# A change to a kernel

A Trainium2 kernel in raw Bass. Each change is traced through the code before it is run; then its result is given, and at the end why.

## The inputs

From the reference program:

~~~python
D_MODEL = 1024
BATCH = 1
SEQ = 256
DEPTH = 2
D_FF = 2816
GDN_HEADS = 8
GDN_DK = 128
GDN_DV = 128
CONV_K = 4
CHUNK = 64
MLA_HEADS = 8
Q_LORA = 384
KV_LORA = 256
QK_NOPE = 128
QK_ROPE = 64
V_HEAD = 128
ROPE_THETA = 10000.0
Q_BLOCK = 128
EPS = 1e-6
N_MOD = 9
GDN_QK = GDN_HEADS * GDN_DK
GDN_V = GDN_HEADS * GDN_DV
GDN_CONV_C = 2 * GDN_QK + GDN_V
MLA_QK = QK_NOPE + QK_ROPE
IN_SIZES = (GDN_CONV_C, GDN_V, GDN_HEADS, GDN_HEADS, Q_LORA, KV_LORA, QK_ROPE, D_MODEL, D_MODEL)
N_IN = GDN_CONV_C + GDN_V + 2 * GDN_HEADS + Q_LORA + KV_LORA + QK_ROPE + 2 * D_MODEL
MEM_LEN = 256
RMS_EPS = 1e-6
NEG_INF = -1e30
FOX_HEAD_DIM = 64
FOX_HEADS = (D_MODEL // 2) // FOX_HEAD_DIM
DIFF_QK_DIM = 64
DIFF_V_DIM = 2 * DIFF_QK_DIM
DIFF_HEADS = (D_MODEL // 2) // DIFF_V_DIM
ATTN_IN_WIDTH = 3 * FOX_HEADS * FOX_HEAD_DIM + FOX_HEADS + DIFF_HEADS * (4 * DIFF_QK_DIM + DIFF_V_DIM)
MLSTM_HEADS = 4
MLSTM_V_DIM = D_MODEL // MLSTM_HEADS
MLSTM_QK_DIM = MLSTM_V_DIM // 2
def setup_inputs(seed=0):
    out = dict(first_inputs(seed))
    for name, value in second_inputs(seed + 1).items():
        if name != "x":
            out[name + "_2"] = value
    return out
def setup_inputs(seed=0):
    import zlib
    import numpy as np
    out = dict(_drawn_inputs(seed))
    spreads = {}
    factors = {'mla_q_lat_gain': 7.07,
     'mla_kv_lat_gain': 3.098,
     'mla_q_norm': 7.186,
     'mla_k_norm': 7.267,
     'mix_norm_2': 4.035,
     'xattn_norm_2': 8.0,
     'mem_norm_2': 8.0,
     'ffn_norm_2': 4.45,
     'diff_lq2_2': 4.779,
     'diff_lk2_2': 8.0,
     'diff_subln_2': 7.915,
     'mlstm_b_i_2': 8.0,
     'mlstm_head_norm_2': 8.0,
     'ffn_conv_b_2': 4.237,
     'final_norm_2': 2.812}
    for name, (base, spread) in spreads.items():
        noise = np.random.default_rng([zlib.crc32(name.encode()), seed]).standard_normal(out[name].shape)
        drawn = base * np.exp(spread * noise) if base else spread * noise
        out[name] = __import__('jax').numpy.asarray(drawn.astype(out[name].dtype))
    for name, factor in factors.items():
        out[name] = (out[name] * factor).astype(out[name].dtype)
    return out
~~~

## The kernel

This version passes the check below. Parts that the changes do not touch are left out, as marked.

~~~python
from contextlib import ExitStack
import math
import numpy as np
import concourse.bass as bass
from concourse import mybir
F32 = mybir.dt.float32
I32 = mybir.dt.int32
ALU = mybir.AluOpType
ACT = mybir.ActivationFunctionType
AXX = mybir.AxisListType.X
P = 128
T = 256
D = 1024
KD = D // P
DEPTH = 2
DFF = 2816
NF = DFF // P
EPS = 1e-6
RING = 5
AHEAD = 3
TPS = 16
NEG = -1e30
GH = 8
MH = 8
FH = 8
# ... lines 26 to 34 stand in the diff
FILL_DIFF = (16, 16, 16, 0, 0, 0)
FILL_MLSTM = (22, 22, 22, 22, 22, 18)
XSCALE = 1.0 / 16
LAMBDA_INIT = 0.8 - 0.6 * math.exp(0.0)
SLABS_1 = 33 + 17 + 3 + 8 + 4 + 3 + 2 + 4 + 4 + 33
SLABS_2 = 2 * (9 + 4 + 4 + 16 + 33)
SLABS = DEPTH * SLABS_1 + SLABS_2
# ... lines 42 to 57 left out
_CS = dict(c=8, fox_bf=1, subln=1, mconv=32, b_i=1, b_f=1, head=8, final=8,
           lq1=64, lk1=64, lq2=64, lk2=64)
_CK = dict(ones=128, ident=128, cmask=512, bmask=512, upper=128, levels=7 * 128, rot=128, half=256,
           freq=1)
def filled(point):
    n = 0
    for name, tiles in MIX_FILL.items():
        n += tiles
# ... lines 66 to 73 stand in the diff
        out[name] = (at, at + n)
        at += n
    return out, at
C1, N1 = columns(_C1)
C2, N2 = columns(_C2)
CS, NS = columns(_CS)
CK, NK = columns(_CK)
EVENTS = ("slab_used", "bank_free", "products_for_dve", "products_for_act", "operands_of_dve", "operands_of_act",
# ... lines 82 to 84 left out
        self.seen = {n: 0 for n in EVENTS}
    def value(self, name, more=0):
        return self.seen[name] + more
    def next(self, name, n=1):
        self.seen[name] += n
        return self.seen[name]
def build(nc, wstream, astream, crow, xT, memT, pos, par1, par2, pars, const, outT):
    ctx = ExitStack()
    with ctx:
# ... lines 94 to 97 left out
        ring = sb("ring", [P, RING, TPS * P])
        x = sb("x", [P, KD, T])
        h = sb("h", [P, KD, T])
        sq = sb("sq", [P, KD, T])
# ... lines 102 to 114 left out
        small = sb("small", [P, 256])
        epsc = sb("epsc", [P, 2])
# ... lines 117 to 119 left out
        psum = ctx.enter_context(nc.psum_tensor("psum", [P, 8, 512], F32))
# ... lines 121 to 123 left out
        ones, ident, upper, rot = K("ones"), K("ident"), K("upper"), K("rot")
        level = [kst[:, CK["levels"][0] + P * s:CK["levels"][0] + P * (s + 1)] for s in range(7)]
        half = [kst[:, CK["half"][0] + P * s:CK["half"][0] + P * (s + 1)] for s in range(2)]
        now = [0]
        def C(name, j=0, n=1):
            a = C1[name][0] + j
            return p1[:, now[0], a:a + n]
        def L2(layer, name, j=0):
            a = C2[name][0] + j
            return p2[:, layer, a:a + 1]
        def S(name, j=0):
            a = CS[name][0] + j
            return psm[:, a:a + 1]
        def area(at, *shape):
            n = int(np.prod(shape))
            v = arena[:, at:at + n]
            if len(shape) == 1:
                return v
            names = "abcd"[:len(shape)]
            kw = {m: s for m, s in zip(names, shape)}
            return v.rearrange(f"p ({' '.join(names)}) -> p {' '.join(names)}", **kw)
# ... lines 145 to 151 left out
        qkv = area(0, 24, T)
        zg = area(6144, 8, T)
        gates = area(8192, 16, T)
        lat = area(12288, 6, T)
        ba = area(13824, 2, T)
        TMP = 14336
# ... lines 158 to 164 left out
        DT = area(TMP + 6144, 8, P)
        vtok = area(TMP + 7168, 8, P)
        vn = area(TMP + 8192, 8, P)
        RB = area(TMP + 9216, 4, P)
        ktok = area(TMP + 9728, 4, P)
        SB = area(TMP + 10240, 4, P)
        qe = area(TMP + 10752, 4, P)
        eg = area(TMP + 11264, 4, P)
        raw = area(8192, RAWS, 2, T + 3)
        rows4 = area(TMP + 7168, 4, 2 * T)
        sql = area(TMP + 6144, 5, T)
# ... lines 176 to 184 stand in the diff
        kr = area(TMP + 5120, T)
        LB = area(TMP + 6144, 2, 2, 2, T)
        PT = area(TMP + 8192, 2, 2, T)
        qa = area(0, 8, T)
# ... lines 189 to 198 left out
        sqm = area(TMP, KD, T)
        stdm, msm = area(TMP + 2048, T), area(TMP + 2048 + T, T)
        xq, xk = area(4096, 8, T), area(TMP + 4096, 8, T)
        xvm = area(2048, 2, 1024)
        GC, BC, NEG_EG = 0, 16, 32
        MX, NM, SM, RC = 64, 72, 80, 88
# ... lines 205 to 210 stand in the diff
        bank_free = sem("bank_free")
        products_for_dve = sem("products_for_dve")
        products_for_act = sem("products_for_act")
        operands_of_dve = sem("operands_of_dve")
        inputs_for_act = sem("inputs_for_act")
        operands_of_act = sem("operands_of_act")
        functions_for_dve = sem("functions_for_dve")
        sems = dict(operands_of_act=operands_of_act, functions_for_dve=functions_for_dve, operands_of_dve=operands_of_dve, inputs_for_act=inputs_for_act)
# ... lines 219 to 229 left out
        fill_moved = sem("fill_moved")
        branch_moved = sem("branch_moved")
        roots_read = sem("roots_read")
# ... lines 233 to 242 left out
        def col(at, b, n=1):
            return small[:, at + b:at + b + n]
# ... lines 245 to 341 left out
        def _(pe):
# ... lines 343 to 348 left out
            def fresh():
                pe.wait_ge(bank_free, cnt.value("bank_free"))
            def linear(nt, kt, rhs, event=None, tps=TPS, burst=False, after={}):
                fresh()
                left = nt * kt
                t = 0
                job = 0
                for n in range(nt):
                    if n % 2 == 0:
                        if job >= 3 and not burst:
                            pe.wait_ge(bank_free, cnt.value("bank_free", job - 2))
                        job += 1
                    out = psum[:, (job - 1) % 4, (n % 2) * T:(n % 2 + 1) * T]
                    for k in range(kt):
                        if event and n == 0:
                            pe.wait_ge(sems[event], cnt.next(event))
                        if t == 0:
                            slab_wait(at[0])
                        mm = pe.matmul(out, lhsT=tile_at(at[0] % RING, t), rhs=rhs(k), start=k == 0,
                                       stop=k == kt - 1)
                        t += 1
                        left -= 1
                        if t == tps or left == 0:
                            mm.then_inc(slab_used, 1)
                            at[0] += 1
                            t = 0
                    if n in after:
                        after[n]()
                cnt.seen["bank_free"] += job
# ... lines 378 to 522 left out
            def memory_filler():
                first, base = at[0], 8 * (at[0] > DEPTH * SLABS_1 + SLABS_2 // 2)
                done = [0]
                at[0] += 8
                def fill(kind, tiles):
                    for f in range(done[0], done[0] + tiles):
                        job, a, k = f // TPS, f // KD % 2, f % KD
                        slot = (first + job) % RING
                        if f % TPS == 0:
                            slab_wait(first + job)
                            if f == 0:
                                pe.wait_ge(operands_of_act, cnt.next("operands_of_act"))
                            if job >= 1 and (kind == "diff" or job >= 2):
                                pe.wait_ge(memory_moved, base + (job if kind == "diff" else job - 1))
                        w = tile_at(slot, f % TPS) if job < 4 else memg[:, k, a * P:(a + 1) * P]
                        v = memg[:, k] if job < 4 else ring[:, slot, k * T:(k + 1) * T]
                        mm = pe.matmul(psum[:, memory_bank(kind, job), a * T:(a + 1) * T], lhsT=w, rhs=v,
                                       start=k == 0, stop=k == KD - 1)
                        if f % TPS == TPS - 1:
                            mm.then_inc(slab_used, 1)
                    done[0] += tiles
                    if kind == "fox" and done[0] == sum(FILL_FOX):
                        pe.wait_ge(memory_moved, base + done[0] // TPS)
                return fill
            def sum_heads(n512, src, first=0):
                for b in range(n512):
                    mm = pe.matmul(psum[:, first + b], lhsT=ones, rhs=src[:, 2 * b:2 * b + 2].rearrange("p a t -> p (a t)"),
                                   start=True, stop=True)
                mm.then_inc(products_for_act, 1)
            def attention(kind, fill=None, tiles=()):
                units = heads_plan(kind)
                n = len(units)
                for i in range(n + 2):
# ... lines 556 to 565 left out
                    if 0 <= i - 1 < n:
# ... lines 567 to 574 left out
                        mm.then_inc(products_for_act, 1)
# ... lines 576 to 597 left out
            def mixer_filler(layer):
                done = [0]
                base = 16 * layer
                def fill(point):
                    for f in range(done[0], filled(point)):
                        job, n, k = f // TPS, f // KD % 2, f % KD
                        i = fill_slab(layer, job)
                        if f % TPS == 0:
                            slab_wait(i)
# ... lines 607 to 613 stand in the diff
                            mm.then_inc(slab_used, 1)
                    done[0] = filled(point)
                return fill
            def branch_filler(layer):
# ... lines 618 to 620 left out
                def fill(kind, tiles):
                    for f in range(done[0], done[0] + tiles):
                        job, n, k = f // TPS, f // KD % 2, f % KD
                        if f % TPS == 0:
                            slab_wait(first + job)
                            if job >= 2:
                                pe.wait_ge(branch_moved, 4 * layer + job - 1)
                        mm = pe.matmul(psum[:, 1 + 2 * (job % 2), n * T:(n + 1) * T],
                                       lhsT=tile_at((first + job) % RING, f % TPS), rhs=go[:, k], start=k == 0,
                                       stop=k == KD - 1)
                        if f % TPS == TPS - 1:
                            mm.then_inc(slab_used, 1)
                    done[0] += tiles
# ... lines 634 to 661 left out
            def inverse(g, fill):
# ... lines 663 to 678 left out
                for s in range(1, 7):
                    for a in range(2):
                        if s > 1 or a == 0:
                            pe.wait_ge(operands_of_dve, cnt.next("operands_of_dve"))
                        four(0, a, EBS[s % 2], TI).then_inc(products_for_act, 1)
# ... lines 684 to 693 left out
            def delta_rule(layer, fill):
                fill("keys")
                pe.wait_ge(operands_of_dve, cnt.next("operands_of_dve"))
# ... lines 697 to 703 stand in the diff
                        pe.wait_ge(operands_of_dve, cnt.next("operands_of_dve"))
                    keys_by_keys(g)
                    fill(f"decay{g}")
                    inverse(g, fill)
                    pe.wait_ge(silu_done, 12 * layer + 12)
                    for u in range(8):
                        j, c = u // 2, u % 2
                        pe.transpose(psum[:, u // 4, u % 4 * P:(u % 4 + 1) * P],
                                     qkv[:, 16 + 4 * g + j, c * P:(c + 1) * P], ident)
# ... lines 713 to 718 stand in the diff
                                       start=True, stop=True)
                    mm.then_inc(products_for_dve, 1)
                    fill(f"u0{g}")
# ... lines 722 to 745 left out
                            mm = pe.matmul(out, lhsT=SB[:, j], rhs=qe[:, j], start=False, stop=True)
                    mm.then_inc(products_for_dve, 1)
            def mla(layer, fill):
# ... lines 749 to 760 stand in the diff
                    for k in range(2):
                        mm = pe.matmul(psum[:, j], lhsT=lat[:, 3 + k, t * P:(t + 1) * P],
# ... lines 763 to 787 stand in the diff
                linear(8, KD, lambda k: h2[:, k], event="operands_of_dve", after={1: norm})
                fresh()
                attention("mem")
                linear(8, KD, lambda k: h[:, k])
# ... lines 792 to 795 left out
            for layer in range(DEPTH):
# ... lines 797 to 804 left out
                down()
                norm()
                freed[layer] = cnt.value("bank_free")
# ... lines 808 to 814 stand in the diff
                linear(8, KD, lambda k: gates[:, 8 + k])
                norm()
                if layer == 0:
# ... lines 818 to 821 left out
            assert at[0] == DEPTH * SLABS_1, at[0]
# ... lines 823 to 831 left out
            fill = memory_filler()
# ... lines 833 to 855 left out
            mm.then_inc(products_for_act, 1)
# ... lines 857 to 861 left out
        def _(act):
            cnt = Count()
            E = nc.scalar.activation
            def log_and_exp():
                nc.scalar.preload_act_table_set("natural_log_exp_and_others")
            def norm(kt, shift=None, dst=None, squared=False, std=std[:]):
                log_and_exp()
                if squared:
                    for k in range(0, kt, 2):
                        act.wait_ge(inputs_for_act, cnt.next("inputs_for_act"))
                        E(sq[:, k:k + 2], x[:, k:k + 2], ACT.Square).then_inc(
                            operands_of_act if k == kt - 2 else functions_for_dve, 1)
                act.wait_ge(norm_summed, cnt.next("norm_summed"))
                E(std, psum[:, 7, 0:T], ACT.Ln, bias=epsc[:, 0:1], scale=1.0 / (kt * P)).then_inc(functions_for_dve, 1)
                act.drain()
                E(std, std, ACT.Exp, scale=-0.5).then_inc(functions_for_dve, 1)
# ... lines 878 to 881 left out
            def memory_gain(layer):
                a = C2["mem"][0]
                for k in range(KD):
                    last = E(memg[:, k], memx[:, k], ACT.Identity, scale=p2[:, layer, a + k:a + k + 1])
                last.then_inc(operands_of_act, 1)
            def memory_evacuator(layer):
                first = DEPTH * SLABS_1 + layer * (SLABS_2 // 2) + 9 + 4
                done = [0]
                def evacuate(kind, tiles):
                    before = done[0] // TPS
                    done[0] += tiles
                    for job in range(before, done[0] // TPS):
# ... lines 894 to 896 left out
                        dst = xk[:, n:n + 2] if job < 4 else xvm[:, :, n * P:n * P + T]
                        E(dst, bank, ACT.Identity).then_inc(memory_moved, 1)
                return evacuate
            def roots(nb, scale, dst, squares=None, first=0):
                squares = rs8b if squares is None else squares
                log_and_exp()
                act.wait_ge(products_for_act, cnt.next("products_for_act"))
                E(dst, psum[:, first:first + nb, :], ACT.Ln, bias=epsc[:, 0:1], scale=scale)
                E(ms8.rearrange("p (b a) t -> p b (a t)", a=2)[:, 0:nb], psum[:, first:first + nb, :], ACT.Identity,
                  bias=epsc[:, 0:1], scale=scale).then_inc(roots_read, 1)
                act.drain()
                E(dst, dst, ACT.Exp, scale=-0.5)
                act.drain()
                E(squares[:, 0:nb], dst, ACT.Square).then_inc(functions_for_dve, 1)
# ... lines 911 to 929 left out
            def mixer(layer):
                base = layer * SLABS_1
# ... lines 932 to 943 left out
                def move(point):
                    for job in range(moved[0], filled(point) // TPS):
                        act.wait_ge(slab_used, fill_slab(layer, job) + 1)
                        b = pair(6 + job % 2)
                        n = 2 * (job % 4)
                        if job < 4:
                            E(raw_of(8 + job), b, ACT.Identity).then_inc(fill_moved, 1)
                        elif job < 8:
                            E(zg[:, n:n + 2], b, ACT.Silu).then_inc(fill_moved, 1)
                        else:
                            E(gates[:, 2 * job - 16:2 * job - 14], b, ACT.Sigmoid).then_inc(fill_moved, 1)
                    moved[0] = filled(point) // TPS
                b = used(0)
                E(ba[:, 0], b[:, 0], ACT.Identity)
                E(ba[:, 1], b[:, 1], ACT.Identity, bias=C("dt")).then_inc(bank_free, 1)
                act.drain()
                E(sp, ba[:, 1], ACT.Abs)
                act.drain()
                E(sp, sp, ACT.Exp, scale=-1.0)
                act.drain()
                E(sp, sp, ACT.Ln, bias=1.0)
                E(ba[:, 0], ba[:, 0], ACT.Sigmoid)
                for j in range(1, 4):
                    E(lat[:, 2 * j - 2:2 * j], used(j), ACT.Identity).then_inc(bank_free, 1)
                act.drain().then_inc(functions_for_dve, 1)
# ... lines 969 to 973 left out
                E(stdk, psum[:, 6, 0:T], ACT.Ln, bias=epsc[:, 0:1], scale=1.0 / (2 * P)).then_inc(functions_for_dve, 1)
                act.drain()
                E(stdq, stdq, ACT.Exp, scale=-0.5)
                E(stdk, stdk, ACT.Exp, scale=-0.5).then_inc(functions_for_dve, 1)
# ... lines 978 to 991 left out
                for g in range(2):
                    act.wait_ge(inputs_for_act, cnt.next("inputs_for_act"))
                    E(DT, DT, ACT.Exp)
                    E(eg, rows4[:, :, P:T], ACT.Exp).then_inc(functions_for_dve, 1)
# ... lines 996 to 999 left out
                    for s in range(1, 7):
                        for a in range(2):
                            act.wait_ge(products_for_act, cnt.next("products_for_act"))
                            E(XB[:, 4 * a:4 * a + 4].rearrange("p a t -> p (a t)"), psum[:, a], ACT.Identity
                              ).then_inc(operands_of_act, 1)
                        if f"level{g}{s}" in MIX_FILL:
                            move(f"level{g}{s}")
                        if g == 0 and s in (2, 3):
                            silu(8 + s)
# ... lines 1009 to 1024 stand in the diff
            def attention(kind, evacuate=None, tiles=()):
                units = heads_plan(kind)
                n = len(units)
                for i in range(n + 2):
                    if i < n:
                        b = i % 2
                        act.wait_ge(inputs_for_act, cnt.next("inputs_for_act"))
                        for m in range(len(units[i]["maps"])):
                            for t in range(2):
                                src = LB[:, b, m, t]
                                if kind == "mem":
                                    src = psum[:, b * 2, t * T:(t + 1) * T]
                                last = E(LB[:, b, m, t], src, ACT.Exp, bias=col(NM, b * 4 + m * 2 + t),
                                         scale=XSCALE if kind == "mem" else 1.0,
                                         **({} if kind == "mlstm" else
                                            dict(accum_out=col(SM, b * 4 + m * 2 + t))))
                        if kind == "mlstm":
                            last = E(col(EM, b * 2, 2), col(EM, b * 2, 2), ACT.Exp)
                        last.then_inc(functions_for_dve, 1)
                    if evacuate:
                        evacuate(kind, tiles[i])
                    if 0 <= i - 1 < n:
                        act.wait_ge(products_for_act, cnt.next("products_for_act"))
# ... lines 1048 to 1055 left out
            def softplus_tail(v, w):
                act.wait_ge(inputs_for_act, cnt.next("inputs_for_act"))
                E(w, v, ACT.Abs)
                act.drain()
                E(w, w, ACT.Exp, scale=-1.0)
                act.drain()
                E(w, w, ACT.Ln, bias=1.0).then_inc(functions_for_dve, 1)
            def conv_silu(n):
                for s in range(n):
                    act.wait_ge(inputs_for_act, cnt.next("inputs_for_act"))
                    E(qkv[:, 2 * s:2 * s + 2], qkv[:, 2 * s:2 * s + 2], ACT.Silu
                      ).then_inc(functions_for_dve, 1)
            def gelu_gates(layer):
                a = C2["cb"][0]
                for s in range(NF):
                    act.wait_ge(inputs_for_act, cnt.next("inputs_for_act"))
# ... lines 1072 to 1118 left out
        def _(dve):
            cnt = Count()
            V = nc.vector
# ... lines 1122 to 1126 left out
            def inverse_root(r=None, m=None, rr=None, events=1):
                r = std[:] if r is None else r
                m = ms[:] if m is None else m
                if events:
                    dve.wait_ge(functions_for_dve, cnt.next("functions_for_dve", events))
                if rr is None:
                    TT(m, m, r, ALU.mult)
                    D()
                    rr = r
                STT(out=m, in0=m, scalar=-0.5, in1=rr, op0=ALU.mult, op1=ALU.mult)
                D()
                STT(out=r, in0=m, scalar=1.5, in1=r, op0=ALU.add, op1=ALU.mult)
                D()
# ... lines 1140 to 1151 left out
                           op1=ALU.mult).then_inc(sems["inputs_for_act" if shifted else "operands_of_dve"], 1)
# ... lines 1153 to 1169 left out
            def jobs(nt, kt, tps=TPS, per=2):
                for j in range((nt + per - 1) // per):
                    n = min(per, nt - per * j)
                    last = (per * j + n) * kt - 1
                    dve.wait_ge(slab_used, cnt.value("slab_used", last // tps + 1))
                    yield per * j, n, psum[:, j % 4, 0:n * T].rearrange("p (a t) -> p a t", a=n)
                cnt.seen["slab_used"] += (nt * kt + tps - 1) // tps
            def copy_out(nt, kt, dst, tps=TPS):
                for n0, n, b in jobs(nt, kt, tps):
                    V.tensor_copy(dst(n0, n), b).then_inc(bank_free, 1)
# ... lines 1180 to 1357 left out
            def conv_taps(dst, src, taps):
# ... lines 1359 to 1362 left out
                for j in range(1, nt):
                    D()
                    for a in range(2):
                        last = STT(out=dst[a], in0=src[:, a, first + j:first + j + T], scalar=taps[j](a),
                                   in1=dst[a], op0=ALU.mult, op1=ALU.add)
                return last
            def conv_layer(n, tap, dst, turn=None, root=None):
                for n0, _, b in jobs(2 * n, KD):
# ... lines 1371 to 1375 left out
                    conv_taps([dst[:, n0], dst[:, n0 + 1]], cbuf,
                                               [lambda a, j=j: tap(j, n0 + a) for j in range(4)]).then_inc(inputs_for_act, 1)
# ... lines 1378 to 1380 left out
            def attention(kind, scale, evacuate=None, tiles=()):
                units = heads_plan(kind)
                n = len(units)
                def stage(i):
# ... lines 1385 to 1387 left out
                    for m in range(nm):
                        s = psum[:, b * 2 + m].rearrange("p (a t) -> p a t", a=2)
                        dst = LB[:, b, m]
                        if kind == "mem":
                            V.tensor_reduce(col(MX, b * 4, 2), s, AXX, ALU.max)
                            continue
# ... lines 1394 to 1399 stand in the diff
                        if kind == "fox":
                            TT(dst, dst, sq[:, i:i + 1].broadcast_to((P, 2, T)), ALU.subtract)
                            D()
                        V.tensor_reduce(col(MX, b * 4 + 2 * m, 2), dst, AXX, ALU.max)
                    D()
                    w = 2 * nm
                    mx, nmx = col(MX, b * 4, w), col(NM, b * 4, w)
                    if kind == "fox":
# ... lines 1408 to 1410 left out
                        TT(nmx, f, mx, ALU.subtract).then_inc(inputs_for_act, 1)
                    elif kind == "mlstm":
# ... lines 1413 to 1415 left out
                        TT(col(EM, b * 2, 2), nmx, f, ALU.subtract).then_inc(inputs_for_act, 1)
                    else:
                        TS(nmx, mx, -(scale if kind == "mem" else 1.0), None, ALU.mult).then_inc(inputs_for_act, 1)
                def normalise(i):
# ... lines 1420 to 1444 left out
                    for t in range(2):
                        r = col(RC, b * 4 + t)
                        if kind == "diff":
                            last = STT(out=LB[:, b, 0, t], in0=LB[:, b, 0, t], scalar=r, in1=LB[:, b, 1, t],
                                       op0=ALU.mult, op1=ALU.subtract)
                        else:
                            last = TS(LB[:, b, 0, t], LB[:, b, 0, t], r, None, ALU.mult)
                    last.then_inc(operands_of_dve, 1)
                for i in range(n + 2):
# ... lines 1454 to 1457 left out
                    if 0 <= i - 2 < n and units[i - 2]["out"]:
# ... lines 1459 to 1461 left out
                        for d, dst in enumerate(units[j]["out"]):
                            last = V.tensor_copy(dst, psum[:, bk, d * T:(d + 1) * T])
# ... lines 1464 to 1547 left out
            def delta_rule(layer):
# ... lines 1549 to 1559 left out
                for g in range(2):
# ... lines 1561 to 1563 left out
                    for u in range(8):
                        j, c = u // 2, u % 2
                        last = TS(DT[:, u], rows4[:, j, c * P:(c + 1) * P],
# ... lines 1567 to 1589 left out
                    for s in range(1, 7):
# ... lines 1591 to 1599 left out
                        for a in range(2):
                            product()
                            v = TTI[:, 4 * a:4 * a + 4]
                            last = TT(v, v, one(4 + a), ALU.subtract)
                            if s < 6:
                                last.then_inc(operands_of_dve, 1)
# ... lines 1606 to 1611 left out
                    for j in range(4):
                        last = TS(RB[:, j], psum[:, 0, j * P:(j + 1) * P], DT[:, 2 * j, P - 1:P], None, ALU.mult)
                    last.then_inc(operands_of_dve, 1)
# ... lines 1615 to 1623 left out
                    for j in range(4):
                        bc = BC + 8 + 4 * g + j
                        last = TS(RB[:, j], RB[:, j], small[:, bc:bc + 1], None, ALU.mult)
                    last.then_inc(operands_of_dve, 1)
# ... lines 1628 to 1630 left out
                    o = qkv[:, 4 * g:4 * g + 4]
                    to_o = V.tensor_copy(o.rearrange("p a t -> p (a t)").rearrange("p (b t) -> p b t", b=2),
                                         psum[:, 4:6, :])
                    if g == 0:
                        to_o.then_inc(operands_of_dve, 1)
                D()
# ... lines 1637 to 1680 stand in the diff
                TT(qr, qr, cs4, ALU.mult)
# ... lines 1682 to 1695 stand in the diff
            def cross(layer):
                root_of_mean(KD * P)
                for n0, n, b in jobs(8, KD):
                    TT(xq[:, n0:n0 + n], b, both(std[:]), ALU.mult).then_inc(bank_free, 1)
                attention("mem", XSCALE)
                residual(KD, None, scaled_to=h2, gain=lambda k: L2(layer, "ffn", k))
            def conv_ffn(layer):
                root_of_mean(KD * P)
                for s in range(NF):
                    dve.wait_ge(slab_used, cnt.next("slab_used"))
# ... lines 1706 to 1711 left out
                    conv_taps([gate4[:, 0], gate4[:, 1]], cbuf,
                              [lambda a, j=j: par("cw", 44 * j + 22 * a) for j in range(3)]).then_inc(inputs_for_act, 1)
# ... lines 1714 to 1718 left out
            def angles():
# ... lines 1720 to 1745 left out
                D().then_inc(inputs_for_act, 1)
# ... lines 1747 to 1750 left out
            TT(sq[:], x[:], x[:], ALU.mult).then_inc(operands_of_dve, 1)
            ada_sums(0)
            dve.wait_ge(inputs_in, 64)
            for layer in range(DEPTH):
                base = layer * SLABS_1
# ... lines 1756 to 1884 left out
            for n0, n, b in jobs(8, KD):
                for t in range(2):
                    last = TS(xv[:, t, n0 * P:n0 * P + T], b[:, t], col(RT, t), None, ALU.mult)
# ... lines 1888 to 1920 left out
def weight_tiles(w):
    w = np.asarray(w)
    k, n = w.shape
    full = -(-n // P) * P
    if full != n:
        w = np.concatenate([w, np.zeros((k, full - n), w.dtype)], 1)
    return w.reshape(k // P, P, full // P, P).transpose(2, 0, 1, 3)
def slabs_of(*parts, tps=TPS):
    tiles = np.concatenate([p.reshape(-1, P, P) for p in parts])
    n = -(-len(tiles) // tps)
    full = np.zeros((n, TPS, P, P), tiles.dtype)
    for s in range(n):
        part = tiles[s * tps:(s + 1) * tps]
        full[s, :len(part)] = part
    return full.transpose(0, 2, 1, 3).reshape(n, P, TPS * P)
# ... lines 1936 to 1955 left out
def lay_out(i):
    w, ada = [], []
    par1, par2 = [], []
    for l in range(DEPTH):
        ada.append(np.asarray(i["ada_w"][l]).T.reshape(ADA, P, D))
        up_slabs = quarter_pair_slabs if l == DEPTH - 1 else pair_slabs
        w.append(up_slabs(i["ffn1_w1"][l], i["ffn1_w3"][l]))
        w.append(quarter_slabs(i["ffn1_w2"][l]))
        win = np.asarray(i["w_in"][l])
        at = np.cumsum([0, 3072, 1024, 8, 8, 384, 256, 64, 1024, 1024])
        qkv, z, b, a, ql, kl, kp, ga, gb = (win[:, at[n]:at[n + 1]] for n in range(9))
        q, k, v = (weight_tiles(qkv[:, n:n + 1024]) for n in (0, 1024, 2048))
# ... lines 1968 to 1981 stand in the diff
        w.append(up_slabs(i["ffn2_w1"][l], i["ffn2_w3"][l]))
        w.append(quarter_slabs(i["ffn2_w2"][l]))
        qn, kn = np.asarray(i["mla_q_norm"][l]), np.asarray(i["mla_k_norm"][l])
        par1.append(np.concatenate([
# ... lines 1986 to 1988 left out
            cols(qn[:P]), cols(np.concatenate([qn[P:], qn[P:]])),
# ... lines 1990 to 2027 left out
    return dict(wstream=stream, astream=np.concatenate(ada), crow=np.asarray(i["c"]).reshape(1, D), xT=act_layout(i["x"]), memT=act_layout(i["mem_2"]),
                pos=np.asarray(i["positions"]).reshape(1, T).astype(np.int32), par1=np.stack(par1),
                par2=np.stack(par2), pars=pars, const=constants())
# ... lines 2031 to 2064 left out
~~~

## The check

Each version is built for the chip and then run in the instruction-level simulator with its race detector on. The run must end, and the outputs must be finite and agree with the reference within bounds. A version can fail by a data race, a semaphore race, a deadlock, NaN or inf, wrong values, a read of memory that it has not written, or a refusal by the build. The simulator fills memory that was never written with NaN and refuses most reads of bytes that still belong to an earlier tile. The race detector takes semaphore waits and drains, with what follows from them, as order. Queue order serves between TensorE's matmuls and transposes, except in the row-tile case below; on another engine it does not order a compute instruction's write after an earlier compute instruction's read, whatever the distance. It also counts as data races, when nothing orders them, two engines on one PSUM bank and 32-partition quadrant, reads included; two matmuls from different row tiles of one tiling mode into one bank and quadrant; and two Pool instructions in which different Q7 cores both read or both write the same 16 partitions, the cores being counted from each operand's start partition. A wait on an engine's compute instruction covers its earlier compute instructions. Most reads of SBUF or PSUM bytes last written under another tensor's name are refused, padding included.

## Change 1, to the kernel above

~~~diff
--- before.py
+++ after.py
@@ -26,9 +26,9 @@
 DH = 4
 LH = 4
 XH = 4
-MIX_FILL = dict(keys=16, queries=16, decay0=38, ti0=4, level01=8, level02=8, u00=6, state0=2, carry0=5, u10=2,
-                decay1=33, ti1=4, u01=6, state1=2, carry1=5, u11=2, out=9, out_root=10,
-                values=16, query_root=20, key_root=24, rope=20)
+MIX_FILL = dict(keys=28, queries=16, decay0=46, ti0=4, level01=8, level02=8, rb0=6, u00=6, state0=2, carry0=5, u10=2,
+                decay1=33, ti1=4, rb1=6, u01=6, state1=2, carry1=5, u11=2, out=9, out_root=10,
+                values=16, key_root=16, rope=16)
 FILL_BRANCH = (8,) * 8 + (0, 0)
 RAWS = 7
 FILL_FOX = (8,) * 10
@@ -66,8 +66,8 @@
         if name == point:
             return n
 def fill_slab(layer, job):
-    return layer * SLABS_1 + 45 + job + (4 if job > 10 else 0) + (1 if job > 11 else 0)
-assert filled("out_root") == 11 * TPS and filled("values") == 12 * TPS and filled("rope") == 16 * TPS
+    return layer * SLABS_1 + 45 + job + (4 if job > 12 else 0) + (1 if job > 13 else 0)
+assert filled("out_root") == 13 * TPS and filled("values") == 14 * TPS and filled("rope") == 16 * TPS
 def columns(table):
     at, out = 0, {}
     for name, n in table.items():
@@ -176,9 +176,10 @@
         stdq, msq, stdk, msk = (area(TMP + 7424 + T * n, T) for n in range(4))
         sp, beta = area(TMP + 8448, T), area(TMP + 8448 + T, T)
         go = area(TMP + 9216, 8, T)
-        qn, qr, kn = area(2048, 8, T), area(4096, 4, T), area(0, 8, T)
+        kn, qn, qr = area(2048, 8, T), area(4096, 8, T), area(0, 4, T)
+        ksq = area(TMP + 6144, 8, T)
         vm = area(6144, 2, 1024)
-        krs = area(TMP, 8, T)
+        krs = sq[:]
         ms8 = area(TMP, 8, T)
         rs8 = area(TMP + 2048, 8, T)
         sq4 = area(TMP + 4096, 4, T)
@@ -205,6 +206,7 @@
         FC, EM = 96, 112
         LAM = 128
         RT = 132
+        RQ, MQ, GAINS = 144, 160, 176
         def bank(b, n=1, w=512):
             return psum[:, b:b + n, 0:w]
         slab_used = sem("slab_used")
@@ -607,7 +609,7 @@
                             if job >= 2:
                                 pe.wait_ge(fill_moved, base + job - 1)
                             else:
-                                pe.wait_ge(roots_read, 5 * layer + 1)
+                                pe.wait_ge(roots_read, 4 * layer + 1)
                         mm = pe.matmul(psum[:, 6 + job % 2, n * T:(n + 1) * T], lhsT=tile_at(i % RING, f % TPS),
                                        rhs=h[:, k], start=k == 0, stop=k == KD - 1)
                         if f % TPS == TPS - 1:
@@ -697,7 +699,7 @@
                 fresh()
                 sum_heads(4, sq)
                 fill("queries")
-                pe.wait_ge(roots_read, 5 * layer + 2)
+                pe.wait_ge(roots_read, 4 * layer + 2)
                 for g in range(2):
                     decay_rows(g)
                     if g == 1:
@@ -713,6 +715,7 @@
                     for j in range(4):
                         mm = pe.transpose(psum[:, 2, j * P:(j + 1) * P], qkv[:, 8 + 4 * g + j, 0:P], ident)
                     mm.then_inc(products_for_act, 1)
+                    fill(f"rb{g}")
                     pe.wait_ge(operands_of_dve, cnt.next("operands_of_dve"))
                     for j in range(4):
                         mm = pe.matmul(psum[:, 0, j * P:(j + 1) * P], lhsT=TTI[:, 2 * j], rhs=RB[:, j],
@@ -749,12 +752,21 @@
                 fill("out")
                 head_sums()
                 fill("out_root")
-                pe.wait_ge(roots_read, 5 * layer + 3)
+                pe.wait_ge(roots_read, 4 * layer + 3)
+                linear(8, 2, lambda k: lat[:, 3 + k], burst=True)
                 linear(12, 3, lambda k: lat[:, k], tps=12)
-                linear(8, 2, lambda k: lat[:, 3 + k], burst=True)
+                fresh()
+                pe.wait_ge(operands_of_dve, cnt.next("operands_of_dve"))
+                sum_heads(4, ksq)
+                pe.wait_ge(operands_of_dve, cnt.next("operands_of_dve"))
+                for t in range(2):
+                    for i in range(MH):
+                        mm = pe.matmul(psum[:, 4, 8 * t + i:8 * t + i + 1], lhsT=sq[:, i, t * P:(t + 1) * P],
+                                       rhs=ones[:, 0:1], start=True, stop=True)
+                mm.then_inc(products_for_act, 1)
                 fill("values")
                 at[0] += 1
-                fresh()
+                pe.wait_ge(roots_read, 4 * layer + 4)
                 slab_wait(at[0])
                 for j in range(4):
                     t, c = j // 2, j % 2
@@ -763,25 +775,18 @@
                                        rhs=ring[:, at[0] % RING, k * 1024 + c * 512:k * 1024 + (c + 1) * 512],
                                        start=k == 0, stop=k == 1)
                 mm.then_inc(slab_used, 1)
+                at[0] += 1
                 cnt.seen["bank_free"] += 4
-                for src, point in enumerate(("query_root", "key_root")):
-                    fill(point)
-                    pe.wait_ge(roots_read, 5 * layer + 3 + src)
-                    pe.wait_ge(operands_of_dve, cnt.next("operands_of_dve"))
-                    for i in range(MH):
-                        out = psum[:, i // 2, i % 2 * T:(i % 2 + 1) * T]
-                        pe.matmul(out, lhsT=ones, rhs=sq[:, i], start=True, stop=False)
-                        mm = pe.matmul(out, lhsT=half[i % 2 if src == 0 else 0],
-                                       rhs=sq4[:, i // 2 if src == 0 else 0], start=False, stop=True)
-                    mm.then_inc(products_for_act, 1)
-                fill("rope")
-                at[0] += 5
+                fill("key_root")
+                fresh()
                 pe.wait_ge(operands_of_dve, cnt.next("operands_of_dve"))
                 for i in range(4):
                     pe.matmul(psum[:, i // 2, i % 2 * T:(i % 2 + 1) * T], lhsT=rot, rhs=qr[:, i], start=True,
                               stop=True)
                 mm = pe.matmul(psum[:, 2, 0:T], lhsT=rot, rhs=kr, start=True, stop=True)
                 mm.then_inc(products_for_dve, 1)
+                fill("rope")
+                at[0] += 2
                 pe.wait_ge(operands_of_dve, cnt.next("operands_of_dve"))
                 attention("mla", branch_filler(layer), FILL_BRANCH)
             def cross(layer):
@@ -808,7 +813,7 @@
                 linear(24, KD, lambda k: h[:, k], event="operands_of_act",
                        after={11: latent_norms, 13: decay_columns, 19: lambda: head_sums(4)})
                 fill = mixer_filler(layer)
-                at[0] += 11
+                at[0] += 13
                 delta_rule(layer, fill)
                 mla(layer, fill)
                 linear(8, KD, lambda k: qn[:, k])
@@ -1009,16 +1014,20 @@
                     act.wait_ge(products_for_act, cnt.next("products_for_act"))
                     E(vtok.rearrange("p (b a) t -> p b (a t)", a=4), psum[:, 0:2, :], ACT.Identity)
                     E(ktok.rearrange("p a t -> p (a t)"), psum[:, 2], ACT.Identity).then_inc(functions_for_dve, 1)
-                    for point in ("u0", "state", "carry", "u1"):
+                    for point in ("rb", "u0", "state", "carry", "u1"):
                         move(f"{point}{g}")
                 move("out")
                 roots(4, 1.0 / P, sq4b)
-                for point in ("out_root", "values", "query_root"):
-                    move(point)
-                roots(4, 1.0 / 192, rs8b, sq4b)
+                move("out_root")
+                act.wait_ge(inputs_for_act, cnt.next("inputs_for_act"))
+                roots(4, 1.0 / 192, rs8b, ksq.rearrange("p (b a) t -> p b (a t)", a=2))
+                move("values")
+                act.wait_ge(products_for_act, cnt.next("products_for_act"))
+                E(small[:, RQ:RQ + 16], psum[:, 4, 0:16], ACT.Ln, bias=epsc[:, 0:1], scale=1.0 / 192
+                  ).then_inc(functions_for_dve, 1)
+                act.drain()
+                E(small[:, RQ:RQ + 16], small[:, RQ:RQ + 16], ACT.Exp, scale=-0.5).then_inc(functions_for_dve, 1)
                 move("key_root")
-                act.wait_ge(inputs_for_act, cnt.next("inputs_for_act"))
-                roots(4, 1.0 / 192, rs8b, sq4b)
                 move("rope")
                 attention("mla")
                 cnt.seen["slab_used"] = base + 78
@@ -1394,6 +1403,10 @@
                         mask = (K("bmask") if kind == "diff" else K("cmask")).rearrange("p (a t) -> p a t", a=2)
                         if kind == "mlstm":
                             TT(dst, mask, sq[:, i:i + 1].broadcast_to((P, 2, T)), ALU.add)
+                        elif kind == "mla":
+                            for t in range(2):
+                                STT(out=dst[:, t], in0=s[:, t], scalar=col(RQ, 8 * t + i), in1=mask[:, t], op0=ALU.mult,
+                                    op1=ALU.add)
                         else:
                             STT(out=dst, in0=s, scalar=scale, in1=mask, op0=ALU.mult, op1=ALU.add)
                         D()
@@ -1637,44 +1650,44 @@
                 TT(sq[:], qkv[:, 0:8], qkv[:, 0:8], ALU.mult).then_inc(operands_of_dve, 1)
             def mla(layer):
                 base = layer * SLABS_1
-                cnt.seen["slab_used"] = base + 56
-                copy_out(12, 3, lambda a, n: area(2048 + a * T, n, T), tps=12)
-                inverse_root(sq[:], ms8, rs8)
-                STT(out=go, in0=qkv[:, 0:8], scalar=C("out_gain"), in1=sq[:], op0=ALU.mult, op1=ALU.mult)
-                D()
-                dve.wait_ge(fill_moved, 16 * layer + 8)
-                TT(go, go, zg, ALU.mult)
-                D()
-                dve.wait_ge(slab_used, base + 60)
+                hv = [slice(0, 64), slice(64, 128)]
+                kp = lat[:, 5]
+                dve.wait_ge(slab_used, base + 59)
                 for j in range(4):
                     V.tensor_copy(kn[:, 2 * j:2 * j + 2], psum[:, j].rearrange("p (a t) -> p a t", a=2)).then_inc(bank_free, 1)
-                dve.wait_ge(slab_used, base + 62)
+                TT(sq4[:, 0], kp, kp, ALU.mult)
+                D()
+                TT(ksq, kn, kn, ALU.mult)
+                D()
+                TT(ksq[0:64], ksq[0:64], sq4[0:64, 0:1].broadcast_to((64, 8, T)), ALU.add).then_inc(operands_of_dve, 1)
+                TT(small[:, GAINS:GAINS + 1], C("kn_nope"), C("qn_nope"), ALU.mult)
+                cnt.seen["slab_used"] = base + 59
+                for n0, n, b in jobs(12, 3, 12):
+                    if n0 < 8:
+                        V.tensor_copy(qn[:, n0:n0 + 2], b).then_inc(bank_free, 1)
+                        continue
+                    if n0 == 8:
+                        inverse_root(sq[:], ms8, rs8)
+                        D().then_inc(inputs_for_act, 1)
+                        STT(out=go, in0=qkv[:, 0:8], scalar=C("out_gain"), in1=sq[:], op0=ALU.mult, op1=ALU.mult)
+                        D()
+                        dve.wait_ge(fill_moved, 16 * layer + 8)
+                        TT(go, go, zg, ALU.mult)
+                    V.tensor_copy(qr[:, n0 - 8:n0 - 6], b).then_inc(bank_free, 1)
+                D()
+                TT(sq[:], qn, qn, ALU.mult)
+                TT(sq4, qr, qr, ALU.mult)
+                D()
+                for e in range(2):
+                    r = hv[e]
+                    last = TT(sq[r, e:8:2], sq[r, e:8:2], sq4[r], ALU.add)
+                last.then_inc(operands_of_dve, 1)
+                TS(qr, qr, C("qn_rope"), None, ALU.mult)
+                TS(kr, kp, C("kn_rope"), None, ALU.mult).then_inc(operands_of_dve, 1)
+                dve.wait_ge(slab_used, base + 64)
                 for j in range(4):
                     t, c = j // 2, j % 2
                     V.tensor_copy(vm[:, t, c * 512:(c + 1) * 512], psum[:, j]).then_inc(bank_free, 1)
-                D()
-                hv = [slice(0, 64), slice(64, 128)]
-                kp = lat[:, 5]
-                TT(sq4, qr, qr, ALU.mult)
-                D()
-                TT(sq[:], qn, qn, ALU.mult)
-                D().then_inc(operands_of_dve, 1)
-                inverse_root(rs8, ms8, sq[:])
-                TT(sq4[:, 0], kp, kp, ALU.mult)
-                D()
-                TT(sq[:], kn, kn, ALU.mult)
-                D().then_inc(operands_of_dve, 1)
-                STT(out=qn, in0=qn, scalar=C("qn_nope"), in1=rs8, op0=ALU.mult, op1=ALU.mult)
-                for i in range(MH):
-                    r = hv[i % 2]
-                    STT(out=qr[r, i // 2], in0=qr[r, i // 2], scalar=C("qn_rope")[r], in1=rs8[r, i],
-                        op0=ALU.mult, op1=ALU.mult)
-                TS(kr, kp, C("kn_rope"), None, ALU.mult)
-                D().then_inc(inputs_for_act, 1)
-                inverse_root(rs8, ms8, sq[:])
-                V.memset(krs, 0.0)
-                D().then_inc(operands_of_dve, 1)
-                STT(out=kn, in0=kn, scalar=C("kn_nope"), in1=rs8, op0=ALU.mult, op1=ALU.mult)
                 dve.wait_ge(products_for_dve, cnt.next("products_for_dve"))
                 cs4 = cosT[:].unsqueeze(1).broadcast_to((P, 4, T))
                 sn4 = sinT[:].unsqueeze(1).broadcast_to((P, 4, T))
@@ -1682,14 +1695,22 @@
                 TT(sq4, psum[:, 0:2, :].rearrange("p b (a t) -> p (b a) t", a=2), sn4, ALU.mult)
                 TT(kr, kr, cosT[:], ALU.mult)
                 TT(std[:], psum[:, 2, 0:T], sinT[:], ALU.mult)
+                V.memset(krs, 0.0)
                 D()
                 TT(qr, qr, sq4, ALU.add)
                 TT(kr, kr, std[:], ALU.add)
-                D()
-                for i in range(MH):
-                    r = hv[i % 2]
-                    TT(krs[r, i], kr[r], rs8[r, i], ALU.mult)
-                D().then_inc(operands_of_dve, 1)
+                inverse_root(rs8, ms8, ksq)
+                STT(out=kn, in0=kn, scalar=small[:, GAINS:GAINS + 1], in1=rs8, op0=ALU.mult, op1=ALU.mult)
+                for e in range(2):
+                    r = hv[e]
+                    last = TT(krs[r, e:8:2], kr[r].unsqueeze(1).broadcast_to((64, 4, T)), rs8[r, e:8:2], ALU.mult)
+                last.then_inc(operands_of_dve, 1)
+                dve.wait_ge(functions_for_dve, cnt.next("functions_for_dve"))
+                TS(small[:, MQ:MQ + 16], psum[:, 4, 0:16], 1.0 / 192, EPS, ALU.mult, ALU.add)
+                D()
+                inverse_root(small[:, RQ:RQ + 16], small[:, MQ:MQ + 16])
+                TS(small[:, RQ:RQ + 16], small[:, RQ:RQ + 16], 192.0 ** -0.5, None, ALU.mult)
+                D()
                 attention("mla", 192.0 ** -0.5, branch_evacuator(layer), FILL_BRANCH)
                 cnt.seen["slab_used"] = base + 70
                 dve.wait_ge(fill_moved, 16 * layer + 16)
@@ -1968,14 +1989,14 @@
         w.append(slabs_of(*[weight_tiles(t) for t in (b, a, ql, kl, np.concatenate([kp, kp], 1))], k, q))
         fills = slabs_of(v, *[weight_tiles(t) for t in (z, ga, gb)])
         qu = np.asarray(i["mla_w_q_up"][l]).reshape(384, MH, 192)
-        w.append(fills[:11])
+        w.append(fills[:13])
+        ku = np.asarray(i["mla_w_kv_up"][l]).reshape(256, MH, 256)
+        w.append(slabs_of(weight_tiles(ku[:, :, :P].reshape(256, -1))))
         w.append(slabs_of(weight_tiles(qu[:, :, :P].reshape(384, -1)), weight_tiles(qu[:, :, P:].reshape(384, -1)),
                           tps=12))
-        ku = np.asarray(i["mla_w_kv_up"][l]).reshape(256, MH, 256)
-        w.append(slabs_of(weight_tiles(ku[:, :, :P].reshape(256, -1))))
-        w.append(fills[11:12])
+        w.append(fills[13:14])
         w.append(token_slabs(ku[:, :, P:].reshape(256, -1), per=1024))
-        w.append(fills[12:])
+        w.append(fills[14:])
         w.append(slabs_of(weight_tiles(i["w_branch_a"][l])))
         w.append(slabs_of(weight_tiles(i["w_branch_b"][l])))
         w.append(slabs_of(weight_tiles(i["w_out"][l])))
~~~

### Trace

1. The hunks, in order.
 - `MIX_FILL`: new tile counts; `rb0`, `rb1` added, `query_root` dropped.
 - `fill_slab`: breaks moved to jobs 13 and 14.
 - Areas: `kn` at 2048, `qn` at 4096, `qr` at 0; new `ksq` at TMP+6144; `krs` becomes `sq[:]`.
 - `small`: columns RQ 144, MQ 160, GAINS 176.
 - `roots_read`: stride 4 instead of 5.
 - PE: `fill(f"rb{g}")`; `mla` reordered, with query sums in bank 4; `at[0] += 13`.
 - ACT: one key `roots` call, then Ln/Exp on RQ.
 - DVE `attention`: mla scores take scalar RQ.
 - DVE `mla`: rewritten.
 - `lay_out`: slab order.

2. Fill sums. keys 28, queries 44, decay0 90, ti0 94, level01 102, level02 110, rb0 116, u00 122, state0 124, carry0 129, u10 131, decay1 164, ti1 168, rb1 174, u01 180, state1 182, carry1 187, u11 189, out 198, out_root 208 = 13·16, values 224, key_root 240, rope 256. The assert holds.

3. Slabs. Jobs 0..12 take 45..57 and `at[0]` becomes 58. Key-up (16 tiles) is 58; query-up (36 tiles at 12) is 59..61; job 13 is 45+13+4 = 62; the token slab is 63; jobs 14 and 15 are 64 and 65; `at[0] += 2` gives 66. `lay_out` packs `fills[:13]`, ku, qu, `fills[13:14]`, the token slab, `fills[14:]`: the same order. DVE waits base+59 for key-up, `jobs(12, 3, 12)` asks 60,60,61,61,62,62, and `vm` waits 64. All agree.

4. Can a longer fill block PE? Tile 32 (job 2) now starts inside `queries` and waits for `fill_moved` base+1. Job 0 ends inside `keys`, and `sum_heads(4, sq)` is issued before `fill("queries")`, so ACT has its product whichever side of that `roots` the unseen move call stands. In `decay0`, tile 80 (job 5) waits for four moves; ACT's loop moves job 2, then 3, then 4, each on its own slab. At `rb0`, tile 112 (job 7) needs six moves, and level02 gave 110//16 = 6. Job 12 in `out` needs 11, and u11 gave 189//16 = 11. Job 13 needs 12; 14 needs 13 (out_root); 15 needs 14 (values). No cycle appears in the printed order; the placing of the decay moves is left out.

5. Gates overlay `raw` (both at 8192). Jobs 8 and 9 can now move at decay1. The last value SiLUs run in g = 0 (`silu(8 + s)` for s 2, 3), and PE waits for 12 `silu_done` before g = 0's transposes, so the convolution reads precede. Job 4 moves earlier into `zg` at 6144, outside `raw`, which ends at 11818.

6. `roots_read`. Two earlier calls, then out and key, make four per layer. The out wait is 4·layer+3 and the `vm` matmuls wait 4·layer+4 before reusing banks 0..3. The first two calls lie in left-out lines; the old stride of 5 with three printed calls fits two.

7. Event counts in `mla`. `operands_of_dve`: DVE posts after `ksq`, after the query squares, on `kr`, and on `krs`; PE waits four times in that order. `inputs_for_act`: one post after `inverse_root(sq[:], ms8, rs8)`, one ACT wait. `functions_for_dve`: out root, key root, Ln, Exp from ACT; three `inverse_root` calls and one explicit wait on DVE take four. `products_for_act`: ksq sums, then query sums, in ACT's order.

8. Do moved areas overwrite live bytes? `kn` at 2048..4096 and `qn` at 4096..6144 cover old keys and values; DVE waits for base+59, a PE matmul after their last PE reads. `qr` at 0 covers `qkv[:, 0:4]`, read by the `go` STT; the copy at n0 = 8 follows that STT's `D()`. `vm` covers `zg`, read by `TT(go, go, zg)`; `D()` after the loop separates them. `ksq` replaces DT and vtok behind base+59, and becomes LB only after `kn` and `krs` have used the root; stage 0 follows several `D()`.

9. ACT's key `roots` writes ms8, rs8 and `ksq`. The first two are free after the `inputs_for_act` post, which follows `inverse_root`'s final drain. PE's reads of `ksq` end with the awaited product.

10. `krs = sq[:]`: is the memset safe while PE reads `sq` for query sums? The memset follows `products_for_dve`, posted by a rotation matmul after those sums. Its partial overwrite follows `D()`. In attention the printed uses of `sq` are for fox and mlstm only. The branch evacuator is left out; its destination is not printed.

11. Chains without an adjacent drain: `TS(qr, ...)` then `TT(qr, qr, cs4)`. The TS on `kr` posts, which covers the earlier TS; PE waits on it, and DVE waits on PE. That orders the pair, and likewise the write of `sq4` after its read.

12. Bank 4. Prior DVE reads into `o` precede the `sq` squares that the head sums consume. PE writes 16 single columns, each start and stop; by the Trainium skill's PSUM page, `first_mm` clears only bits, not the neighbours' data. ACT reads after the product; DVE reads after the Ln's post, so the two readers do not meet. Does mla attention write bank 4 before DVE's TS? The fourth operand post comes before that TS, which is a concern. Scores use banks 0 and 2 and branch fills 1 and 3. Probability transposes and outputs need `normalise`, which queues after the TS and its `D()`. Their bank numbers are left out, but the dependency holds for any bank.

13. Banks 0..3: `fresh()` covers query evacuations before `ksq` sums, and `vm` evacuations before the rotation. The rotation's banks are read before the fourth post.

14. Arithmetic. `sq` adds rope squares at `sq[r, e:8:2]`, head 2j+e against half e of pair j. `ksq` adds `kp` squares only on rows 0..63, once despite the duplicated halves. Out column 8t+i has tokens on partitions, matching `s[:, t]` with `col(RQ, 8 * t + i)`. The query root commutes past rotation and dot product; the gains multiply into `kn`; 192^-0.5 is folded into RQ once. The mask is added after scaling, as before.

15. Legality. Slices on partitions 64 start alike in every operand; each DVE op has one PSUM input at most; `small` has 256 columns and GAINS is 176, clear of the printed offsets. Ln after Sigmoid relies on automatic table loads, as the printed Exp on DT after `move` does.

16. No fault is found. The riskiest access is DVE's bank 4 read after the fourth post, closed by the probabilities that PE needs first. The rest of the doubt lies in left-out lines such as the branch evacuator and head plan. The forecast is a pass.

Verdict before the run: it passes the check (chance of passing: 84 in 100).

### Result

The version passed the check. It also gave the right result on a Trainium2 chip.

## Why change 1 passed

A near version failed with a data race:

~~~text
RaceCondition: Single-core race (core 0)
WRITE(ring) without proper synchronization with prior op READ(ring) which is PE instruction #1594, but this WRITE is only synchronized with PE instructions through #1588. The current op is SDMA packets on HWDGE queue of SP (qSPDynamicHW) engines 0,1,2,3,4,5,6,7,8,9,10,11,12,13,14,15 (#161 on engine 0).
Prior Instruction I-3096 :  PE Matmult out=[dt.float32@psum_set+1024:[[4096, 128], [1, 512]]] in=[dt.float32@ring_set+5120:[[10240, 128], [1, 512]], dt.float32@arena_set+13440:[[26200, 128], [1, 128]]] start_tensor_calc=False stop_tensor_calc=True tile_size=(128, 128) tile_position=(0, 0) 
[cut]
~~~

From that version to this one:

~~~diff
--- before.py
+++ after.py
@@ -67,6 +67,6 @@
             return n
 def fill_slab(layer, job):
-    return layer * SLABS_1 + 45 + job + (5 if job > 12 else 0)
-assert filled("out_root") == 13 * TPS and filled("rope") == 16 * TPS
+    return layer * SLABS_1 + 45 + job + (4 if job > 12 else 0) + (1 if job > 13 else 0)
+assert filled("out_root") == 13 * TPS and filled("values") == 14 * TPS and filled("rope") == 16 * TPS
 def columns(table):
     at, out = 0, {}
@@ -766,4 +766,5 @@
                 mm.then_inc(products_for_act, 1)
                 fill("values")
+                at[0] += 1
                 pe.wait_ge(roots_read, 4 * layer + 4)
                 slab_wait(at[0])
@@ -786,5 +787,5 @@
                 mm.then_inc(products_for_dve, 1)
                 fill("rope")
-                at[0] += 3
+                at[0] += 2
                 pe.wait_ge(operands_of_dve, cnt.next("operands_of_dve"))
                 attention("mla", branch_filler(layer), FILL_BRANCH)
@@ -1020,5 +1021,5 @@
                 move("out_root")
                 act.wait_ge(inputs_for_act, cnt.next("inputs_for_act"))
-                roots(4, 1.0 / 192, ksq.rearrange("p (b a) t -> p b (a t)", a=2))
+                roots(4, 1.0 / 192, rs8b, ksq.rearrange("p (b a) t -> p b (a t)", a=2))
                 move("values")
                 act.wait_ge(products_for_act, cnt.next("products_for_act"))
@@ -1684,5 +1685,5 @@
                 TS(qr, qr, C("qn_rope"), None, ALU.mult)
                 TS(kr, kp, C("kn_rope"), None, ALU.mult).then_inc(operands_of_dve, 1)
-                dve.wait_ge(slab_used, base + 63)
+                dve.wait_ge(slab_used, base + 64)
                 for j in range(4):
                     t, c = j // 2, j % 2
@@ -1994,6 +1995,7 @@
         w.append(slabs_of(weight_tiles(qu[:, :, :P].reshape(384, -1)), weight_tiles(qu[:, :, P:].reshape(384, -1)),
                           tps=12))
+        w.append(fills[13:14])
         w.append(token_slabs(ku[:, :, P:].reshape(256, -1), per=1024))
-        w.append(fills[13:])
+        w.append(fills[14:])
         w.append(slabs_of(weight_tiles(i["w_branch_a"][l])))
         w.append(slabs_of(weight_tiles(i["w_branch_b"][l])))
~~~

`slab_used` is one running count. It frees a ring slot safely only if PE finishes slabs in stream order. The easiest place to break this is `fill("values")`, which runs before the token slab's matmuls.

Here `fill_slab` gives job 13 slab 45+13+4 = 62, the skipped `at[0] += 1` makes the token slab 63, jobs 14 and 15 are 64 and 65, and `w.append(fills[13:14])` packs the same order. `filled("values") == 14 * TPS` keeps job 13 wholly ahead.

In the near version `(5 if job > 12 else 0)` put job 13 at 63 and left the token slab at 62, so job 13's increment came first. The message fits exactly. Ring offset 5120 is slot 2 (62 % 5) plus 1024, k = 1 and c = 0. Arena 13440 is `lat[:, 4, P:2P]`, t = 1. PSUM offset 1024 is bank 2, j = 2. That is the sixth token matmul, so #1588 is likely job 13's last. The DMA overwrote slot 2, likely with slab 67; the loader's lines are left out.

The near `dve.wait_ge(slab_used, base + 63)` could likewise be met by job 13; the printed part of the message does not report this.

One line of the diff is a separate repair. The near `roots(4, 1.0 / 192, ksq...)` passed `ksq` as `dst` and left the squares to the default `rs8b`, while `inverse_root(rs8, ms8, ksq)` expects the root in `rs8` and its square in `ksq`. That swap would give wrong values rather than this race, and the printed message does not show it.

The rule comes from the code's counter and slot reuse; the message confirms it. The simulator run and the chip run passed separately.

The trace in hindsight. Step 3 decided it: slabs 58 to 65 are consumed in packed order, and `jobs(12, 3, 12)` recounts to 60, 60, 61, 61, 62, 62. It compared indices but never said that `slab_used` counts a prefix, so that consuming out of order frees an unread slot; step 16 named bank 4 as the riskiest access instead. The sums of step 2 and the moves of step 4 recount as written. Steps 4, 6, 10 and 12 rested partly on left-out lines (decay moves, two `roots` calls, the branch evacuator, output banks), and step 15 on automatic table loads. The pass settles those doubts for the simulator, and the chip run gave the right result.

To carry over. When a change reorders jobs that share a ring released by one running count, list the slab index of each release in issue order and check that it rises by one each time, with packing and consumer waits to match.
